# Attention phase rescheduled: separate buffers and earlier slots for the second modulation piece, earlier output-projection weight splits, and swapped probability-transpose copies between the Scalar and Vector engines

A Trainium2 kernel in raw Bass, reviewed for correctness before it was run.

## The reference

~~~python
import jax, jax.numpy as jnp
from jax import lax
import numpy as np
D_MODEL = 1024
BATCH = 1
SEQ = 128
DEPTH = 2
DEC_BATCH = 1
DEC_SEQ = 512
PAST_LEN = 128
GRID_W = 64
N_HEADS = 8
N_KV_HEADS = 2
HEAD_DIM = 64
ROPE_AXIS_DIM = HEAD_DIM // 2
ROPE_THETA = 10000.0
Q_BLOCK = 128
D_ATTN = N_HEADS * HEAD_DIM
D_KV = N_KV_HEADS * HEAD_DIM
CHUNK = 128
N_SGU_GROUPS = 4
SGU_GROUP_DIM = 64
D_SGU = N_SGU_GROUPS * SGU_GROUP_DIM
CONV_WIDTH = 3
N_CONV_GROUPS = 4
D_CONV = 256
D_MIX = D_ATTN + D_SGU + D_CONV
D_IN = D_ATTN + 2 * D_KV + 2 * D_SGU + 3 * D_CONV
N_EXPERT_GROUPS = 4
EXPERTS_PER_GROUP = 4
N_EXPERTS = N_EXPERT_GROUPS * EXPERTS_PER_GROUP
TOP_K_IN_GROUP = 2
D_EXPERT = 256
EPS = 1e-6
kernel_name = 'hybrid_diffusion_parallel_heads_step'
def rms_norm(x, g):
    xf = x.astype(jnp.float32)
    y = xf * lax.rsqrt(jnp.mean(xf * xf, axis=-1, keepdims=True) + EPS)
    return (y * g.astype(jnp.float32)).astype(x.dtype)
def axial_rope_tables(n):
    rows = n // GRID_W
    row = jnp.repeat(jnp.arange(rows, dtype=jnp.float32), GRID_W)
    col = jnp.tile(jnp.arange(GRID_W, dtype=jnp.float32), rows)
    half = ROPE_AXIS_DIM // 2
    inv_freq = 1.0 / (ROPE_THETA ** (jnp.arange(half, dtype=jnp.float32) * 2.0 / ROPE_AXIS_DIM))
    ang = jnp.stack([row[:, None] * inv_freq, col[:, None] * inv_freq], axis=1)
    return jnp.cos(ang), jnp.sin(ang)
def apply_axial_rope(x, cos, sin):
    B, n, H, Dh = x.shape
    xf = x.astype(jnp.float32).reshape(B, n, H, 2, 2, ROPE_AXIS_DIM // 2)
    a = xf[..., 0, :]
    b = xf[..., 1, :]
    cs = cos[None, :, None]
    sn = sin[None, :, None]
    out = jnp.stack([a * cs - b * sn, b * cs + a * sn], axis=-2)
    return out.reshape(B, n, H, Dh).astype(x.dtype)
def block_attention(q, k, v):
    B, L, H, Dh = q.shape
    KV = k.shape[2]
    G = H // KV
    nb = L // Q_BLOCK
    qb = jnp.moveaxis(q.reshape(B, nb, Q_BLOCK, KV, G, Dh), 1, 0)
    scale = Dh ** -0.5
    def one_block(qblk):
        s = jnp.einsum('bqkgd,bmkd->bkgqm', qblk, k).astype(jnp.float32) * scale
        p = jax.nn.softmax(s, axis=-1).astype(v.dtype)
        return jnp.einsum('bkgqm,bmkd->bqkgd', p, v)
    o = lax.map(one_block, qb)
    return jnp.moveaxis(o, 0, 1).reshape(B, L, H * Dh)
def chunk_sgu(u, v, w_s, b_s):
    B, L, C = v.shape
    nc = L // CHUNK
    vr = v.reshape(B, nc, CHUNK, N_SGU_GROUPS, SGU_GROUP_DIM)
    mixed = jnp.einsum('gpq,bnqgc->bnpgc', w_s, vr) + jnp.transpose(b_s)[:, :, None]
    return u * mixed.reshape(B, L, C)
def short_gated_conv(bg, cg, xs, w):
    z = cg * xs
    zp = jnp.pad(z, ((0, 0), (1, 1), (0, 0)))
    conv = zp[:, :-2] * w[0] + zp[:, 1:-1] * w[1] + zp[:, 2:] * w[2]
    return bg * conv
def hierarchical_moe(h, rg_w, rg_b, re_w, re_b, w1, w3, w2):
    B, L, D = h.shape
    t = h.reshape(B * L, D)
    g_logits = (t @ rg_w + rg_b).astype(jnp.float32)
    g_prob = jax.nn.softmax(g_logits, axis=-1)
    g_idx = jnp.argmax(g_logits, axis=-1)
    p_g = jnp.take_along_axis(g_prob, g_idx[:, None], axis=-1)
    e_all = jnp.einsum('td,gde->tge', t, re_w) + re_b
    e_logits = jnp.take_along_axis(e_all, g_idx[:, None, None], axis=1)[:, 0].astype(jnp.float32)
    e_prob = jax.nn.softmax(e_logits, axis=-1)
    top_v, top_i = lax.top_k(e_prob, TOP_K_IN_GROUP)
    top_v = top_v / jnp.sum(top_v, axis=-1, keepdims=True)
    expert_id = g_idx[:, None] * EXPERTS_PER_GROUP + top_i
    weight = (p_g * top_v).astype(t.dtype)
    gates = jnp.sum(jax.nn.one_hot(expert_id, N_EXPERTS, dtype=t.dtype) * weight[..., None], axis=1)
    hid = jax.nn.silu(jnp.einsum('td,edf->tef', t, w1)) * jnp.einsum('td,edf->tef', t, w3)
    out = jnp.einsum('tef,efd->td', hid * gates[:, :, None], w2)
    return out.reshape(B, L, D)
def trunk_layer(x, mod, p, rope, ctx_kv):
    B, L, _ = x.shape
    shift1, scale1, gate1, shift2, scale2, gate2 = jnp.split(mod[:, None, :], 6, axis=-1)
    h = rms_norm(x, p['norm1']) * (1.0 + scale1) + shift1
    proj = h @ p['w_in']
    sizes = (D_ATTN, D_KV, D_KV, D_SGU, D_SGU, D_CONV, D_CONV, D_CONV)
    offs = [int(o) for o in np.cumsum(sizes)[:-1]]
    q, k, v, su, sv, cb, cc, cx = jnp.split(proj, offs, axis=-1)
    q = rms_norm(q.reshape(B, L, N_HEADS, HEAD_DIM), p['q_norm'])
    k = rms_norm(k.reshape(B, L, N_KV_HEADS, HEAD_DIM), p['k_norm'])
    v = v.reshape(B, L, N_KV_HEADS, HEAD_DIM)
    if rope is not None:
        q = apply_axial_rope(q, rope[0], rope[1])
        k = apply_axial_rope(k, rope[0], rope[1])
    if ctx_kv is not None:
        k_all = jnp.concatenate([k, ctx_kv[0]], axis=1)
        v_all = jnp.concatenate([v, ctx_kv[1]], axis=1)
    else:
        k_all, v_all = k, v
    attn = block_attention(q, k_all, v_all)
    sgu = chunk_sgu(su, sv, p['sgu_w'], p['sgu_b'])
    conv = short_gated_conv(cb, cc, cx, p['conv_w'])
    on = p['out_norm']
    merged = jnp.concatenate([
        rms_norm(attn, on[:D_ATTN]),
        rms_norm(sgu, on[D_ATTN:D_ATTN + D_SGU]),
        rms_norm(conv, on[D_ATTN + D_SGU:]),
    ], axis=-1)
    x = x + gate1 * (merged @ p['w_out'])
    h2 = rms_norm(x, p['norm2']) * (1.0 + scale2) + shift2
    x = x + gate2 * hierarchical_moe(h2, p['router_g_w'], p['router_g_b'], p['router_e_w'],
                                     p['router_e_b'], p['moe_w1'], p['moe_w3'], p['moe_w2'])
    return x, k, v
def setup_inputs(seed: int = 0) -> dict:
    key = jax.random.key(seed)
    ks = jax.random.split(key, 32)
    f32 = jnp.float32
    def nrm(k, shape, scale):
        return jax.random.normal(k, shape, f32) * scale
    def gain(k, shape):
        return 1.0 + 0.02 * jax.random.normal(k, shape, f32)
    D = D_MODEL
    return {
        'x_prompt': nrm(ks[0], (BATCH, SEQ, D), 1.0),
        'x_sample': nrm(ks[1], (DEC_BATCH, DEC_SEQ, D), 1.0),
        'cache_k': nrm(ks[2], (DEC_BATCH, DEPTH, PAST_LEN, N_KV_HEADS, HEAD_DIM), 1.0),
        'cache_v': nrm(ks[3], (DEC_BATCH, DEPTH, PAST_LEN, N_KV_HEADS, HEAD_DIM), 0.5),
        'c': nrm(ks[4], (DEC_BATCH, D), 1.0),
        'c_ctx': nrm(ks[5], (D,), 1.0),
        'w_ada': nrm(ks[6], (DEPTH, D, 6 * D), 0.5 * D ** -0.5),
        'b_ada': nrm(ks[7], (DEPTH, 6 * D), 0.02),
        'norm1': gain(ks[8], (DEPTH, D)),
        'w_in': nrm(ks[9], (DEPTH, D, D_IN), D ** -0.5),
        'q_norm': gain(ks[10], (DEPTH, HEAD_DIM)),
        'k_norm': gain(ks[11], (DEPTH, HEAD_DIM)),
        'sgu_w': nrm(ks[12], (DEPTH, N_SGU_GROUPS, CHUNK, CHUNK), CHUNK ** -0.5),
        'sgu_b': gain(ks[13], (DEPTH, N_SGU_GROUPS, CHUNK)),
        'conv_w': nrm(ks[14], (DEPTH, CONV_WIDTH, D_CONV), CONV_WIDTH ** -0.5),
        'out_norm': gain(ks[15], (DEPTH, D_MIX)),
        'w_out': nrm(ks[16], (DEPTH, D_MIX, D), D_MIX ** -0.5),
        'norm2': gain(ks[17], (DEPTH, D)),
        'router_g_w': nrm(ks[18], (DEPTH, D, N_EXPERT_GROUPS), D ** -0.5),
        'router_g_b': nrm(ks[19], (DEPTH, N_EXPERT_GROUPS), 0.01),
        'router_e_w': nrm(ks[20], (DEPTH, N_EXPERT_GROUPS, D, EXPERTS_PER_GROUP), D ** -0.5),
        'router_e_b': nrm(ks[21], (DEPTH, N_EXPERT_GROUPS, EXPERTS_PER_GROUP), 0.01),
        'moe_w1': nrm(ks[22], (DEPTH, N_EXPERTS, D, D_EXPERT), D ** -0.5),
        'moe_w3': nrm(ks[23], (DEPTH, N_EXPERTS, D, D_EXPERT), D ** -0.5),
        'moe_w2': nrm(ks[24], (DEPTH, N_EXPERTS, D_EXPERT, D), D_EXPERT ** -0.5),
        'final_norm': gain(ks[25], (D,)),
    }
def reference(x_prompt, x_sample, cache_k, cache_v, c, c_ctx, w_ada, b_ada, norm1, w_in,
              q_norm, k_norm, sgu_w, sgu_b, conv_w, out_norm, w_out, norm2, router_g_w,
              router_g_b, router_e_w, router_e_b, moe_w1, moe_w3, moe_w2, final_norm):
    def layer_params(l):
        return dict(norm1=norm1[l], w_in=w_in[l], q_norm=q_norm[l], k_norm=k_norm[l],
                    sgu_w=sgu_w[l], sgu_b=sgu_b[l], conv_w=conv_w[l], out_norm=out_norm[l],
                    w_out=w_out[l], norm2=norm2[l], router_g_w=router_g_w[l],
                    router_g_b=router_g_b[l], router_e_w=router_e_w[l], router_e_b=router_e_b[l],
                    moe_w1=moe_w1[l], moe_w3=moe_w3[l], moe_w2=moe_w2[l])
    xp = x_prompt
    ctx_ks = []
    ctx_vs = []
    for l in range(DEPTH):
        mod_ctx = jax.nn.silu(c_ctx)[None, :] @ w_ada[l] + b_ada[l]
        xp, k_l, v_l = trunk_layer(xp, mod_ctx, layer_params(l), None, None)
        ctx_ks.append(k_l)
        ctx_vs.append(v_l)
    y_prompt = rms_norm(xp, final_norm)
    new_cache_k = jnp.stack(ctx_ks, axis=1)
    new_cache_v = jnp.stack(ctx_vs, axis=1)
    cos, sin = axial_rope_tables(x_sample.shape[1])
    xs = x_sample
    for l in range(DEPTH):
        mod_lat = jax.nn.silu(c) @ w_ada[l] + b_ada[l]
        xs, _, _ = trunk_layer(xs, mod_lat, layer_params(l), (cos, sin),
                               (cache_k[:, l], cache_v[:, l]))
    y_sample = rms_norm(xs, final_norm)
    return (y_prompt, y_sample, new_cache_k, new_cache_v)
_drawn_inputs = setup_inputs
def setup_inputs(seed=0):
    import zlib
    import numpy as np
    out = dict(_drawn_inputs(seed))
    spreads = {}
    factors = {'cache_k': 3.337,
     'cache_v': 2.776,
     'norm1': 2.748,
     'q_norm': 8.0,
     'sgu_b': 8.0,
     'out_norm': 3.333,
     'norm2': 4.001,
     'router_g_b': 7.496,
     'router_e_b': 8.0,
     'final_norm': 2.801}
    for name, (base, spread) in spreads.items():
        noise = np.random.default_rng([zlib.crc32(name.encode()), seed]).standard_normal(out[name].shape)
        drawn = base * np.exp(spread * noise) if base else spread * noise
        out[name] = __import__('jax').numpy.asarray(drawn.astype(out[name].dtype))
    for name, factor in factors.items():
        out[name] = (out[name] * factor).astype(out[name].dtype)
    return out
~~~

## The kernel before

This version passed the check below.

Parts that the change does not touch are left out, as marked.

~~~python
from contextlib import ExitStack
import concourse.bass as bass
from concourse import mybir
P = 128
D = 1024
DEPTH = 2
NT = 5
NLT = 4
CTX = 4
TOK = NT * P
KD = D // P
NH, NKV, HD = 8, 2, 64
D_IN = 2048
NG, NE, EPG = 4, 16, 4
F = 256
EPS = 1e-6
U = 2048
N = 512
RAWS = 4
HLS = 3
PAIRS = 2 * TOK
MINB = NE
MAXB = PAIRS // P + NE
LB = MAXB
NOROW = 8192
CACHE, CTXK = 4, 5
NKEY = 6
# ... lines 28 to 32 left out
ALU = mybir.AluOpType
ACT = mybir.ActivationFunctionType
X = mybir.AxisListType.X
STREAM, START = [("ada", 0, n) for n in range(8)], [0]
# ... lines 37 to 41 left out
POS = {u: i for i, u in enumerate(STREAM)}
PER_LAYER = {
# ... lines 44 to 50 left out
    "q_hi": NT, "q_lo": NT, "qT_psum": 2 * NT, "qT": 2 * NT, "scores": NT * NH, "nmax": NT * NH, "prob": NT * NH,
    "pT_psum": NT * NH, "pT": NT * NH, "pv": 4 * NT, "oT": 4 * NT, "oT_psum": 4 * NT,
    "attn_done": 4 * NT, "ss3a": NT, "ss3b": 2 * NT, "rstd3a": NT, "rstd3b": NT, "mrg_ready": 3 * NT, "mT_psum": KD, "mT_hi": 2 * KD, "mT_lo": 2 * KD,
    "gate1_row": 32, "scale2_row": 32, "shift2_row": 32, "gate2_row": 32, "oproj_psum": 2 * NT, "oproj": 2 * NT,
# ... lines 55 to 60 left out
def build(nc, I, O):
    with ExitStack() as ctx:
        def sb(name, shape, dt=F32):
            return ctx.enter_context(nc.sbuf_tensor(name, shape, dt))
        sems = {}
        def sem(name):
            if name not in sems:
                sems[name] = ctx.enter_context(nc.semaphore(name))
            return sems[name]
        modrow = [nc.dram_tensor(f"modrow{l}", [2, 6 * D], F32, kind="Internal").ap() for l in range(DEPTH)]
        h2s = [nc.dram_tensor(f"h2s{l}", [TOK, D], F32, kind="Internal").ap() for l in range(DEPTH)]
        ys = nc.dram_tensor("ys", [MAXB * P, D], F32, kind="Internal").ap()
# ... lines 73 to 83 left out
        tabs = sb("tabs", [P, NT, 2, 2, HD])
        misc = sb("misc", [P, 1280])
        cw = misc[:, 0:768].rearrange("p (w n) -> p w n", w=3)
        sgw = misc[:, 768:1280].rearrange("p (g q) -> p g q", g=4)
        sgb = sb("sgb", [P, 4])
        rw = sb("rw", [P, KD, NG + NE])
# ... lines 90 to 106 left out
        ps = ctx.enter_context(nc.psum_tensor("ps", [P, 8, 512], F32))
        actHk = actH[:, :].rearrange("p (k t) -> p k t", k=KD)
        actLk = actL[:, :].rearrange("p (k t) -> p k t", k=KD)
        kk = actH[:, 0:3072].rearrange("p (c n) -> p c n", c=4)
        pT = [t.rearrange("p (v n) -> p v n", v=NKV) for t in (pool[:, 5120:6400], tabs[:, :, :, :, :].rearrange("p t a b d -> p (t a b d)"))]
        oT = [pool[:, c:c + P] for c in (11520, 11648)]
        qT = actL[:, 0:2048].rearrange("p (b h n) -> p b h n", b=2, h=NH)
# ... lines 114 to 119 left out
        mrg = pool[:, 0:5120].rearrange("p (t n) -> p t n", t=NT)
        aux = pool[:, 5120:10240]
        pbuf = pool[:, 10240:11776]
        kv = pool[:, 11776:13312].rearrange("p (j n) -> p j n", j=NKEY)
# ... lines 124 to 126 left out
        hf = pbuf[:, 0:1280].rearrange("p (b n) -> p b n", b=2)
        sv = aux[:, 0:1280].rearrange("p (t n) -> p t n", t=NT)
        z = aux[:, 1280:2560].rearrange("p (t n) -> p t n", t=NT)
        zp = aux[:, 2560:3840].rearrange("p (t n) -> p t n", t=NT)
        zn = aux[:, 3840:5120].rearrange("p (t n) -> p t n", t=NT)
        sgT = pbuf[:, 1024:1536].rearrange("p (g q) -> p g q", g=4)
        junk3, junk4 = aux[:, 4608:5120], aux[:, 4096:4352]
        prob = pbuf[:, 0:1280].rearrange("p (b n) -> p b n", b=2)
        grow = aux[:, 0:2048].rearrange("p (c n) -> p c n", c=2)
        arow = aux[:, 2048:4096].rearrange("p (c n) -> p c n", c=2)
        n2row = aux[:, 4096:5120]
        h2T = [r.rearrange("p (k n) -> p k n", k=KD) for r in (aux[:, 4096:5120], pool[:, 4096:5120])]
        srow = pool[:, 0:2048].rearrange("p (c n) -> p c n", c=2)
        h2b = pool[:, 2048:4096].rearrange("p (b n) -> p b n", b=2)
        otmp = pool[:, 10240:12288].rearrange("p (b n) -> p b n", b=4)
        junk2 = pool[:, 12288:13312]
        frow = tabs[:, :, :, :, :].rearrange("p t a b d -> p (t a b d)")[:, 0:D]
        piece = [misc[:, 0:N], aux[:, 2560:3072], aux[:, 2560:3072]]
        bpiece = [misc[:, N:2 * N], aux[:, 3072:3584], aux[:, 3072:3584]]
        mraw = [[raw[:, 0, :], raw[:, 1, :], raw[:, 2, :]],
                [raw[:, 3, :], pool[:, 0:2048], pool[:, 2048:4096]]]
        xg = pool[:, 9216:11264].rearrange("p (b n) -> p b n", b=2)
        hid = pool[:, 11264:11776]
        yb = pool[:, 11776:12800]
        yo = (yb, pool[:, 7168:8192])
        rt = pool[:, 11264:13312]
        used = [0]
        def tmp(*shape, dt=F32):
            n = 1
            for s_ in shape:
                n *= s_
# ... lines 158 to 172 left out
        M = tmp(2, NT, NE)
        Mb = tmp(NT, NE, dt=BF16)
        cmp4 = tmp(NE, 4)
        more, incl, base = tmp(1 + NE), tmp(NE), tmp(NE)
        q, eb, qd, own = tmp(10), tmp(10), tmp(10), tmp(10)
        first_, qb = tmp(10), tmp(10, dt=BF16)
        oneb = tmp(10, LB, dt=BF16)
        tl = tmp(10, 2, LB, dt=BF16)
        eb26 = tmp(32)
        one_r = pool[:, 10240:10880].bitcast(BF16).rearrange("p (c n) -> p c n", c=10)
        s_raw = [sem(f"raw_loaded{i}") for i in range(RAWS)]
        flat = ps[:, :, :].rearrange("p b n -> p (b n)")
        ORDER = (CTX, 0, 1, 2, 3)
        none, third = (0,) * NH, (0, 0, 2, 2, 1, 1, 1, 1)
        ADA_AT = none + third + none + third + none
        PIECE_AT = [u for u in range(NT * NH) if ADA_AT[u] and sum(ADA_AT[:u + 1]) % KD == 0]
        W_AT = {36: 8}
        def ada_bank(l, q):
            return 7 if q else 6 if l else 5
        block = ctx.enter_context(nc.Block())
        def at(name, l, n):
            return l * PER_LAYER[name] + n
        def unit_used(eng, i):
            kind, l, n = STREAM[i]
            if kind == "ada":
                eng.wait_ge(sem("ada_read"), at("ada_read", l, n + 1))
            else:
                eng.wait_ge(sem("w_lo"), at("w_lo", l, n + 1))
        def unit_loaded(eng, kind, l, n):
            i = POS[kind, l, n]
            eng.wait_ge(s_raw[i % RAWS], 16 * (i // RAWS + 1))
        def w_read(eng, l, i):
            if i % 2 == 0:
                eng.wait_ge(sem("w_used"), at("w_used", l, i // 2 + 1))
            elif i < 8:
                eng.wait_ge(sem("proj"), at("proj", l, NT * (i // 2 + 1)))
            else:
                eng.wait_ge(sem("oproj_psum"), at("oproj_psum", l, NT * (i // 2 - 3)))
        @block.sync
        def _(sp):
# ... lines 213 to 242 left out
            for l in range(DEPTH):
                for i in range(START[l], START[l + 1]):
                    kind, ll, n = STREAM[i]
                    if i == START[l] + (20 if l == 0 else 12):
# ... lines 247 to 257 left out
                        sp.dma_start(O["new_v"][0, l].rearrange("s h d -> s (h d)"), kv[:, CTXK, P:]).then_inc(sem("out_done"), 16)
                    if l > 0 and i < START[l] + RAWS:
                        sp.wait_ge(sem("moe_split_done"), at("moe_split_done", l - 1, 1))
                        sp.wait_ge(sem(f"y_in{NT - 2}"), 32 * l)
                    elif i >= RAWS:
                        unit_used(sp, i - RAWS)
                    if 3 <= i < 3 + NT:
# ... lines 265 to 356 left out
        def _(pl):
# ... lines 358 to 367 left out
            def link(ins):
                steps[0] += 1
                ins.then_inc(sem("pool_step"), 1)
                pl.wait_ge(sem("pool_step"), steps[0])
            def rstd(src, dst, n, width, ready, count, done):
                pl.wait_ge(ready, count)
                link(pl.tensor_scalar(dst, src, 1.0 / width, EPS, ALU.mult, ALU.add))
                pl.tensor_tensor(dst, dst, nhalf[:, 0:n], ALU.pow).then_inc(done, 1)
            def row(ap):
                return ap.partition_broadcast(P)
            def bias_in(l, q):
                if q == 1:
                    pl.wait_ge(sem("conv_done"), at("conv_done", l, 1))
                elif q == 2:
                    pl.wait_ge(sem("piece_done"), at("piece_done", l, q))
                for j in range(4):
                    c = q * U + j * N
                    pl.dma_start(bpiece[q][32 * j:32 * j + 32, :], I["b_ada"][l, c:c + N].partition_broadcast(32)).then_inc(sem("bias_in"), 16)
            def piece_out(l, q):
                pl.wait_ge(sem("piece_done"), at("piece_done", l, q + 1))
                for j in range(4):
                    c = q * U + j * N
                    pl.dma_start(modrow[l][:, c:c + N], piece[q][32 * j:32 * j + 2, :]).then_inc(sem("piece_out"), 16)
            def rstd1(l):
                for t in range(NT):
                    rstd(stat[:, t:t + 1], stat[:, 8 + t:9 + t], 1, D, sem("ss1"), at("ss1", l, t + 1), sem("rstd1"))
            bias_in(0, 0)
            rstd1(0)
            first = pairs = 0
            for l in range(DEPTH):
                pl.wait_ge(sem("hT_psum"), at("hT_psum", l, KD))
                pl.memset(zp[:, :, :], 0.0).then_inc(sem("zpn_zero"), 1)
                pl.memset(zn[:, :, :], 0.0).then_inc(sem("zpn_zero"), 1)
                for i in range(2 * NT):
                    n = NH if i < NT else NKV
                    c = 8 * (i % 2)
                    rstd(stat[:, 16 + c:16 + c + n], stat[:, 32 + c:32 + c + n], n, HD, sem("ssqk"), at("ssqk", l, i + 1), sem("rqk"))
                tap = lambda w: cw[:, w, :].unsqueeze(1).to_broadcast([P, NT, 256])
                pl.wait_ge(sem("shifted"), at("shifted", l, 96))
                pl.wait_ge(sem("taps_loaded"), at("taps_loaded", l, 32))
                link(pl.tensor_tensor(zp[:, :, :], zp[:, :, :], tap(0), ALU.mult))
                link(pl.tensor_tensor(z[:, :, :], z[:, :, :], tap(1), ALU.mult))
                link(pl.tensor_tensor(zn[:, :, :], zn[:, :, :], tap(2), ALU.mult))
                link(pl.tensor_tensor(z[:, :, :], z[:, :, :], zp[:, :, :], ALU.add))
                link(pl.tensor_tensor(z[:, :, :], z[:, :, :], zn[:, :, :], ALU.add))
                pl.tensor_tensor(mrg[:, :, 768:], mrg[:, :, 768:], z[:, :, :], ALU.mult).then_inc(sem("conv_done"), 1)
                def attn_stats(t):
                    pl.wait_ge(sem("ss3a"), at("ss3a", l, t + 1))
                    c = 32 + 3 * t
                    link(pl.tensor_scalar(stat[:, c:c + 1], stat[:, c:c + 1], 1.0 / 512, EPS, ALU.mult, ALU.add))
                    pl.tensor_tensor(stat[:, c + 16:c + 17], stat[:, c:c + 1], nhalf[:, 0:1], ALU.pow).then_inc(sem("rstd3a"), 1)
                def rest_stats(t):
                    pl.wait_ge(sem("ss3b"), at("ss3b", l, 2 * t + 2))
                    c = 33 + 3 * t
                    link(pl.tensor_scalar(stat[:, c:c + 2], stat[:, c:c + 2], 1.0 / 256, EPS, ALU.mult, ALU.add))
                    pl.tensor_tensor(stat[:, c + 16:c + 18], stat[:, c:c + 2], nhalf[:, 0:2], ALU.pow).then_inc(sem("rstd3b"), 1)
                bias_in(l, 1)
                rest_stats(0)
                attn_stats(0)
                piece_out(l, 1)
                bias_in(l, 2)
                rest_stats(1)
                attn_stats(1)
                rest_stats(2)
                attn_stats(2)
                piece_out(l, 2)
                pl.wait_ge(sem("piece_out"), at("piece_out", l, 128))
                for c in range(2):
                    pl.dma_start(arow[:, c, :], row(modrow[l][c, 4 * D:5 * D])).then_inc(sem("scale2_row"), 16)
                rest_stats(3)
                rest_stats(4)
                attn_stats(3)
                attn_stats(4)
# ... lines 441 to 449 left out
                if l + 1 < DEPTH:
                    bias_in(l + 1, 0)
                for t in range(NT):
                    xs = x[:, t, 0:N]
# ... lines 454 to 498 left out
        def _(act):
# ... lines 500 to 519 left out
            for l in range(DEPTH):
                def split_hi(i):
                    unit_loaded(act, "w", l, i)
                    if i >= HLS:
                        w_read(act, l, i - HLS)
                    act.activation(wH[:, i % HLS, :], raw[:, POS["w", l, i] % RAWS, :], ACT.Copy).then_inc(sem("w_hi"), 1)
                split_hi(0)
                for k in range(KD):
# ... lines 528 to 536 left out
                    act.wait_ge(sem("h_full"), at("h_full", l, 2 * k + 2))
                    act.activation(actHk[:, k, :], hf[:, k % 2, :], ACT.Copy).then_inc(sem("h_hi"), 1)
                    if k == 2:
                        split_hi(1)
                split_hi(2)
                def q_hi(t):
                    act.wait_ge(sem("q_final"), at("q_final", l, ORDER[t] + 1))
                    if t:
                        act.wait_ge(sem("qT_psum"), at("qT_psum", l, 2 * t))
                    act.activation(qhl[:, :, 0, :], mrg[:, ORDER[t], 0:512].rearrange("p (h d) -> p h d", h=NH), ACT.Copy
                                   ).then_inc(sem("q_hi"), 1)
                def keys_out(j):
                    act.wait_ge(sem("kT_psum"), at("kT_psum", l, j + 1))
                    act.activation(kk[:, :, j * P:(j + 1) * P], ps[:, 4 + j % 2, :].rearrange("p (c n) -> p c n", c=4),
                                   ACT.Copy).then_inc(sem("kk"), 1)
                act.wait_ge(sem("params_loaded"), at("params_loaded", l, 15 * 16))
                done = 3
                for gi in range(4 * NT):
                    nb, t = divmod(gi, NT)
                    bank = ps[:, gi % 8, :]
                    if t == 0:
                        while done < min(8, 2 * nb + 4):
                            split_hi(done)
                            done += 1
                    if nb == 3 and t == 0:
                        act.wait_ge(sem("k_final"), at("k_final", l, NT))
                        w_read(act, l, 5)
                        kf = kv[:, :, 0:P].rearrange("p j (v d) -> p j v d", v=NKV)
                        for v in range(NKV):
                            act.activation(kdup[0][:, :, v, :, :], kf[:, :, v, :].unsqueeze(2).to_broadcast([P, NKEY, 2, HD]), ACT.Copy
                                           ).then_inc(sem("k_hi"), 1)
                        act.wait_ge(sem("front_used"), at("front_used", l, 1))
                        q_hi(0)
                        act.wait_ge(sem("sgT_psum"), at("sgT_psum", l, 1))
                        act.activation(sgT[:, :, :].rearrange("p g q -> p (g q)"), ps[:, 6, :], ACT.Copy).then_inc(sem("sgT_ready"), 1)
                        keys_out(0)
                        keys_out(1)
                    act.wait_ge(sem("proj"), at("proj", l, gi + 1))
                    free = sem("proj_read")
                    if nb == 0:
                        act.activation(mrg[:, t, 512:1024], bank, ACT.Square).then_inc(sem("sq"), 1)
                        act.activation(mrg[:, t, 0:512], bank, ACT.Copy).then_inc(free, 1)
                    elif nb == 1:
                        j = t if t < CTX else CTXK
                        act.wait_ge(sem("ssqk"), at("ssqk", l, t + 1))
                        act.activation(mrg[:, t, 768:768 + P], bank[:, 0:P], ACT.Square).then_inc(sem("sq"), 1)
                        act.activation(kv[:, j, :], bank[:, 0:256], ACT.Copy).then_inc(sem("kv_raw"), 1)
                        act.activation(mrg[:, t, 512:768], bank[:, 256:512], ACT.Copy).then_inc(free, 1)
                    elif nb == 2:
                        act.wait_ge(sem("ssqk"), at("ssqk", l, NT + t + 1))
                        act.activation(sv[:, t, :], bank[:, 0:256], ACT.Copy).then_inc(sem("sv_raw"), 1)
                        act.activation(mrg[:, t, 768:1024], bank[:, 256:512], ACT.Copy).then_inc(free, 1)
                    else:
                        act.activation(z[:, t, :], bank[:, 0:256], ACT.Copy).then_inc(free, 1)
                for j in range(2, NKEY):
                    keys_out(j)
                def q_out(t, r):
                    act.wait_ge(sem("qT_psum"), at("qT_psum", l, 2 * t + r + 1))
                    act.activation(qT[:, t % 2, 4 * r:4 * r + 4, :].rearrange("p h n -> p (h n)"), ps[:, 7, :], ACT.Copy
                                   ).then_inc(sem("qT"), 1)
                def oT_out(p):
                    act.wait_ge(sem("pv"), at("pv", l, p + 1))
                    if p >= 2:
                        act.wait_ge(sem("oT_psum"), at("oT_psum", l, p - 1))
                    act.activation(oT[p % 2], ps[:, 6, 0:P], ACT.Copy).then_inc(sem("oT"), 1)
                act.wait_ge(sem("kT_psum"), at("kT_psum", l, NKEY))
                def square(t, a, b, c):
# ... lines 604 to 611 left out
                    if t == 0:
                        act.wait_ge(sem("conv_done"), at("conv_done", l, 1))
                        act.wait_ge(sem("sgu_done"), at("sgu_done", l, 4))
                    else:
                        act.wait_ge(sem("ss3b"), at("ss3b", l, 2 * t))
                    square(t, 512, 768, 33 + 3 * t)
                    act.wait_ge(sem("ss3b"), at("ss3b", l, 2 * t + 1))
                    square(t, 768, 1024, 34 + 3 * t)
                q_out(0, 0)
                q_out(0, 1)
                q_hi(1)
                for u in range(NT * NH + 4):
                    if u % 2 == 0 and 2 <= u < NT * NH + 2:
                        w = u - 2
                        keys = 5 * P if w >= NH else P
                        act.wait_ge(sem("pT_psum"), at("pT_psum", l, w + 1))
                        if w >= 4:
                            act.wait_ge(sem("pv"), at("pv", l, w // 2 - 1))
                        act.activation(pT[w // 2 % 2][:, 0, 0:keys], flat[:, 4 * N:4 * N + keys], ACT.Copy).then_inc(sem("pT"), 1)
                    elif u % 2 and u >= 5:
                        oT_out((u - 5) // 2)
                    if u < NT * NH:
                        t, h = divmod(u, NH)
                        keys = 5 * P if t else P
                        act.wait_ge(sem("nmax"), at("nmax", l, u + 1))
                        if u >= 2:
                            act.wait_ge(sem("pT_psum"), at("pT_psum", l, u - 1))
                        act.activation(prob[:, u % 2, 0:keys], flat[:, 2 * N * (u % 2):2 * N * (u % 2) + keys], ACT.Exp, bias=nmax[:, u % 2:u % 2 + 1],
                            accum_out=rsum[:, u % 16:u % 16 + 1]).then_inc(sem("prob"), 1)
                    if u in W_AT:
                        split_hi(W_AT[u])
                    if u == NLT * NH + 5:
                        rest_squares(NT - 1)
                    if u == NLT * NH + 6:
                        attn_square(NLT - 1)
                    if u % NH == 4 and u > NH:
                        rest_squares(u // NH - 1)
                    if u < NLT * NH:
                        t, h = divmod(u, NH)
                        if h < 2:
                            q_out(t + 1, h)
                        if h == 6 and t:
                            attn_square(t - 1)
                        if h == 2 and t + 2 < NT:
                            q_hi(t + 2)
                attn_square(NT - 1)
                for k in range(KD):
                    act.wait_ge(sem("mT_psum"), at("mT_psum", l, k + 1))
                    on = cols[:, k:k + 1]
                    act.activation(actHk[:, k, 0:512], ps[:, 5 + 2 * (k % 2), :], ACT.Identity, scale=on).then_inc(sem("mT_hi"), 1)
                    act.activation(actHk[:, k, 512:640], ps[:, 6, 0:P], ACT.Identity, scale=on).then_inc(sem("mT_hi"), 1)
                    if k == 1:
                        split_hi(9)
                for i in range(10, 12):
                    split_hi(i)
                act.wait_ge(sem("out_done"), 32 * (l + 1))
                def mean_square(t, half):
                    act.wait_ge(sem("x_attn" if half else "x_half"), at("x_attn" if half else "x_half", l, t + 1))
                    if half or t:
                        act.wait_ge(sem("ss2"), at("ss2", l, NT * half + t))
                    c = t if half else 16 + t
                    act.activation(junk2[:, 0:N], x[:, t, half * N:half * N + N], ACT.Square, scale=D ** -0.5,
                                   accum_out=stat[:, c:c + 1]).then_inc(sem("ss2"), 1)
                def h2_store(t):
                    act.wait_ge(sem("h2"), at("h2", l, t + 1))
                    act.dma_start(h2s[l][t * P:(t + 1) * P, :], h2b[:, t % 2, :]).then_inc(sem(f"h2_stored{t % 2}"), 16)
                def h2T_out(t):
# ... lines 679 to 682 left out
                    act.activation(h2T[t % 2].rearrange("p k n -> p (k n)"), ps[:, b0:b0 + 2, :].rearrange("p b n -> p (b n)"),
                                   ACT.Copy).then_inc(sem("h2T"), 1)
                for t in range(NT):
                    mean_square(t, 0)
# ... lines 687 to 701 left out
                def m_split(i, parity, pair):
                    act.wait_ge(sem(f"m_raw{i}{parity}"), (pair + 1) * (32 if i < 2 else 16))
                    act.activation(wH[:, i, :], mraw[parity][i], ACT.Copy).then_inc(sem(f"m_hi{i}"), 1)
                w_read(act, l, 11)
                m_split(0, 0, pairs)
# ... lines 707 to 712 left out
                def x_hi(h, b):
                    act.wait_ge(sem("m_tx"), b * 2 + h + 1)
                    act.activation(actH[:, N * h:N * h + N], ps[:, 1 + h, :], ACT.Copy).then_inc(sem("m_xh"), 1)
                def silu(b, parity):
                    act.wait_ge(sem("m_w13"), b * 2 + 2)
                    act.activation(hid[:, 0:F], ps[:, 6 * parity, 0:F], ACT.Silu).then_inc(sem("m_sg"), 1)
                def block_body(b, parity, pair, left):
                    m_split(2, parity, pair)
                    act.wait_ge(sem("m_th"), b + 1)
                    act.activation(hTH.rearrange("p k n -> p (k n)"), ps[:, 3, 0:F], ACT.Copy).then_inc(sem("m_hh"), 1)
                    if left >= 2:
                        x_hi(0, b + 2)
# ... lines 725 to 731 left out
                    act.wait_ge(sem(f"m_ys{parity}"), pair * 16 + 16)
                    act.activation(yo[parity], ps[:, 4:6, :].rearrange("p b n -> p (b n)"), ACT.Copy).then_inc(sem("m_y"), 1)
                act.wait_ge(sem("ctl_ready"), at("ctl_ready", l, 1))
                h = act.value_load(ctl[0:1, 0:1], min_val=MINB // 2 - 2, max_val=MAXB // 2 - 2) + 1
# ... lines 736 to 763 left out
        def _(dve):
# ... lines 765 to 770 left out
                return ap.unsqueeze(len(ap.shape)).to_broadcast([*ap.shape, n])
            def mid(ap, n):
                return ap.unsqueeze(1).to_broadcast([P, n, *ap.shape[1:]])
            dve.memset(cpad[:, 2 * KD:], 0.0).then_inc(sem("cpad_zero"), 1)
            dve.wait_ge(sem("consts_loaded"), 48)
            dve.tensor_copy(upper[:, :], rt[:, 0:P]).then_inc(sem("upper_ready"), 1)
            dve.tensor_copy(iota[:, :], rt[:, P:2 * P]).then_inc(sem("upper_ready"), 1)
            dve.memset(ones[:, :], 1.0).then_inc(sem("upper_ready"), 1)
            dve.wait_ge(sem("upper_ready"), 3)
            def piece_add(l, q):
                dve.wait_ge(sem("ada_read"), at("ada_read", l, KD * (q + 1)))
                dve.wait_ge(sem("bias_in"), at("bias_in", l, 64 * (q + 1)))
                if q == 2:
                    dve.wait_ge(sem("piece_out"), at("piece_out", l, 64))
                elif l:
                    dve.wait_ge(sem("piece_out"), at("piece_out", l, 0))
                dve.tensor_tensor(piece[q], ps[:, ada_bank(l, q), :], bpiece[q], ALU.add).then_inc(sem("piece_done"), 1)
            def modc_out(l):
                dve.wait_ge(sem("modc_psum"), at("modc_psum", l, 1))
                for i in range(4):
                    dve.tensor_copy(modc[:, :, :].rearrange("p (j i) c -> p i j c", i=4)[:, i],
                                    ps[:, 7, i * P:(i + 1) * P].rearrange("p (j r) -> p j r", r=32)[:, :, 0:2]).then_inc(sem("modc_in"), 1)
                dve.wait_ge(sem("modc_in"), 4 * (l + 1))
                if l == 0:
                    dve.wait_ge(sem("norm1_loaded"), 16 * DEPTH)
                dve.scalar_tensor_tensor(out=modc[:, KD:, :], in0=modc[:, KD:, :], scalar=1.0,
                                         in1=bc(cols[:, KD * (1 + l):KD * (2 + l)], 2), op0=ALU.add, op1=ALU.mult
# ... lines 798 to 805 left out
            for l in range(DEPTH):
                def split_lo(i):
                    dve.wait_ge(sem("w_hi"), at("w_hi", l, i + 1))
                    dve.tensor_tensor(wL[:, i % HLS, :], raw[:, POS["w", l, i] % RAWS, :], f32(wH[:, i % HLS, :]),
                                      ALU.subtract).then_inc(sem("w_lo"), 1)
                split_lo(0)
                for k in range(KD):
                    dve.wait_ge(sem("h_hi"), at("h_hi", l, k + 1))
                    dve.tensor_tensor(actLk[:, k, :], hf[:, k % 2, :], f32(actHk[:, k, :]), ALU.subtract
                                      ).then_inc(sem("h_lo"), 1)
                    if k == 2:
                        split_lo(1)
                split_lo(2)
                dve.wait_ge(sem("params_loaded"), at("params_loaded", l, 15 * 16))
                link(dve.tensor_scalar(gains[:, 0, :], gains[:, 0, :], float(HD) ** -0.5, None, ALU.mult))
# ... lines 821 to 833 left out
                for gi in range(4 * NT):
                    nb, t = divmod(gi, NT)
                    if t == 0:
                        while done < min(8, 2 * nb + 4):
                            split_lo(done)
                            done += 1
                    if nb == 3 and t == 0:
                        kf = kv[:, :, 0:P].rearrange("p j (v d) -> p j v d", v=NKV)
                        for v in range(NKV):
# ... lines 843 to 846 left out
                    if nb < 2:
                        H = NH if nb == 0 else NKV
                        final = "q_final" if nb == 0 else "k_final"
                        j = t if t < CTX else CTXK
                        W = H * HD
# ... lines 852 to 872 left out
                        dve.wait_ge(sem(final), at(final, l, t + 1))
                    elif nb == 3:
                        dve.wait_ge(sem("proj_read"), at("proj_read", l, gi + 1))
                        dve.tensor_tensor(z[:, t, :], z[:, t, :], ps[:, gi % 8, 256:512], ALU.mult
# ... lines 877 to 903 left out
                    dve.wait_ge(sem("rstd3a"), at("rstd3a", l, t + 1))
                    dve.wait_ge(sem("attn_done"), at("attn_done", l, 4 * t + 4))
                    scale_branch(t, 0)
                q_lo(1)
                for u in range(NT * NH + 4):
                    if u < NT * NH:
                        t, h = divmod(u, NH)
                        keys = 5 * P if t else P
                        dve.wait_ge(sem("scores"), at("scores", l, u + 1))
                        if u >= 2:
                            dve.wait_ge(sem("prob"), at("prob", l, u - 1))
                        dve.tensor_reduce(nmax[:, u % 2:u % 2 + 1], flat[:, 2 * N * (u % 2):2 * N * (u % 2) + keys], X, ALU.max, negate=True).then_inc(sem("nmax"), 1)
                    if u % 2 and 3 <= u < NT * NH + 2:
                        w = u - 2
                        keys = 5 * P if w >= NH else P
                        dve.wait_ge(sem("pT_psum"), at("pT_psum", l, w + 1))
                        if w >= 4:
                            dve.wait_ge(sem("pv"), at("pv", l, w // 2 - 1))
                        dve.tensor_copy(pT[w // 2 % 2][:, 1, 0:keys], flat[:, 4 * N:4 * N + keys]).then_inc(sem("pT"), 1)
                    if u % 2 and u >= 5:
                        pair_out((u - 5) // 2)
                    if u in W_AT:
                        split_lo(W_AT[u])
                    if u >= 16 and u % 8 == 0:
                        normalise_rest(u // 8 - 2)
                        normalise_attn(u // 8 - 2)
                    if u == NT * NH:
                        normalise_rest(NT - 1)
                    if u < NLT * NH:
                        t, h = divmod(u, NH)
                        if h == 2 and t + 2 < NT:
                            q_lo(t + 2)
                    if u in PIECE_AT:
                        piece_add(l, 1 + PIECE_AT.index(u))
                normalise_attn(NT - 1)
                for k in range(KD):
                    dve.wait_ge(sem("mT_hi"), at("mT_hi", l, 2 * k + 2))
                    on = cols[:, k:k + 1]
                    dve.scalar_tensor_tensor(out=actLk[:, k, 0:512], in0=ps[:, 5 + 2 * (k % 2), :], scalar=on, in1=f32(actHk[:, k, 0:512]),
                                             op0=ALU.mult, op1=ALU.subtract).then_inc(sem("mT_lo"), 1)
                    dve.scalar_tensor_tensor(out=actLk[:, k, 512:640], in0=ps[:, 6, 0:P], scalar=on,
                                             in1=f32(actHk[:, k, 512:640]), op0=ALU.mult, op1=ALU.subtract
                                             ).then_inc(sem("mT_lo"), 1)
                    if k == 1:
                        split_lo(9)
                for i in range(10, 12):
                    split_lo(i)
                dve.wait_ge(sem("scale2_row"), at("scale2_row", l, 32))
                dve.wait_ge(sem("norm2_row"), at("norm2_row", l, 16))
                for c in range(2):
                    dve.scalar_tensor_tensor(out=arow[:, c, :], in0=arow[:, c, :], scalar=1.0, in1=n2row,
                                             op0=ALU.add, op1=ALU.mult).then_inc(sem("a2_row"), 1)
                dve.wait_ge(sem("gate1_row"), at("gate1_row", l, 32))
                dve.wait_ge(sem("mT_psum"), at("mT_psum", l, KD))
                for t in range(NT):
                    dve.wait_ge(sem("oproj_psum"), at("oproj_psum", l, t + 1))
                    if t >= 4:
# ... lines 961 to 1137 left out
        def _(pe):
# ... lines 1139 to 1157 left out
            def modc_cols(l):
                pe.wait_ge(sem("piece_done"), at("piece_done", l, 1))
                for i in range(4):
                    m = pe.transpose(ps[:, 7, i * P:(i + 1) * P], piece[0][:, i * P:(i + 1) * P], ident[:, :])
# ... lines 1162 to 1166 left out
            for l in range(DEPTH):
# ... lines 1168 to 1186 left out
                for i in range(8):
                    nb, half = divmod(i, 2)
                    for k in range(4):
# ... lines 1190 to 1206 left out
                        if nb == 3 and kt == 4:
# ... lines 1208 to 1210 left out
                            for g in range(4):
                                m = pe.transpose(ps[:, 6, g * P:(g + 1) * P], sgw[:, g, :], ident[:, :])
                            m.then_inc(sem("sgT_psum"), 1)
                        if nb == 3 and kt in (5, 6):
                            pe.wait_ge(sem("k_lo"), at("k_lo", l, NKV))
# ... lines 1216 to 1235 left out
                for u in range(NT * NH + 4):
# ... lines 1237 to 1249 left out
                    if 2 <= u < NT * NH + 2:
# ... lines 1251 to 1253 left out
                        if w:
                            pe.wait_ge(sem("pT"), at("pT", l, w))
                        for c in range(nk):
                            m = pe.transpose(ps[:, 4 + c // 4, (c % 4) * P:(c % 4) * P + P], prob[:, w % 2, c * P:(c + 1) * P], ident[:, :])
# ... lines 1258 to 1262 left out
                    if u % 2 == 0 and u >= 4:
                        p = u // 2 - 2
                        pe.wait_ge(sem("pT"), at("pT", l, 2 * p + 2))
                        if p:
                            pe.wait_ge(sem("attn_done"), at("attn_done", l, p))
# ... lines 1268 to 1273 left out
                    if u < NLT * NH:
                        t, h = divmod(u, NH)
                        if h < 2:
                            if h == 0 and t:
                                pe.wait_ge(sem("piece_done"), at("piece_done", l, 1 + sum(p_ < u for p_ in PIECE_AT)))
                            q_round(t + 1, h)
                        elif h == 2:
# ... lines 1281 to 1416 left out
def shape_constants():
# ... lines 1418 to 1432 left out
    pcon[:, 30:40] = np.tile(np.arange(NT) * 128 - NOROW, 2)
# ... lines 1434 to 1438 left out
    return {
        "k_ident": np.eye(P, dtype=np.float32),
        "k_iota": np.tile(np.arange(P, dtype=np.float32), (P, 1)),
# ... lines 1442 to 1445 left out
_OUTS = [("y_prompt", (1, 128, 1024)), ("y_sample", (1, 512, 1024)),
         ("new_k", (1, 2, 128, 2, 64)), ("new_v", (1, 2, 128, 2, 64))]
def kernel(**inputs):
# ... lines 1449 to 1453 left out
    for name, a in {**inputs, **shape_constants()}.items():
        a = np.ascontiguousarray(a)
        arrays[f"in_{name}"] = a
        I[name] = nc.dram_tensor(f"in_{name}", a.shape, mybir.dt.from_np(a.dtype), kind="ExternalInput").ap()
    for name, shape in _OUTS:
        O[name] = nc.dram_tensor(f"out_{name}", shape, F32, kind="ExternalOutput").ap()
# ... lines 1460 to 1463 left out
~~~

## The change

The change makes the modulation pieces 1 and 2 independent by moving piece 1 and its bias into the spent `sgw` columns of `misc`. Its bias load can then start once the `sgw` transposes are done, and its matmuls run in the first attention tile instead of the second. Weight split 8 moves to u = 33 of the attention loop and split 9 moves into that loop at u = 37, so split 9 no longer interrupts the merge transposes. The even and odd probability-transpose copies swap engines, so that the Vector engine does not do a copy and `pair_out` in the same trip.

~~~diff
--- before.py
+++ after.py
@@ -140,10 +140,10 @@
         h2b = pool[:, 2048:4096].rearrange("p (b n) -> p b n", b=2)
         otmp = pool[:, 10240:12288].rearrange("p (b n) -> p b n", b=4)
         junk2 = pool[:, 12288:13312]
         frow = tabs[:, :, :, :, :].rearrange("p t a b d -> p (t a b d)")[:, 0:D]
-        piece = [misc[:, 0:N], aux[:, 2560:3072], aux[:, 2560:3072]]
-        bpiece = [misc[:, N:2 * N], aux[:, 3072:3584], aux[:, 3072:3584]]
+        piece = [misc[:, 0:N], misc[:, 768:1280], aux[:, 2560:3072]]
+        bpiece = [misc[:, N:2 * N], misc[:, 768:1280], aux[:, 3072:3584]]
         mraw = [[raw[:, 0, :], raw[:, 1, :], raw[:, 2, :]],
                 [raw[:, 3, :], pool[:, 0:2048], pool[:, 2048:4096]]]
         xg = pool[:, 9216:11264].rearrange("p (b n) -> p b n", b=2)
         hid = pool[:, 11264:11776]
@@ -183,11 +183,11 @@
         s_raw = [sem(f"raw_loaded{i}") for i in range(RAWS)]
         flat = ps[:, :, :].rearrange("p b n -> p (b n)")
         ORDER = (CTX, 0, 1, 2, 3)
         none, third = (0,) * NH, (0, 0, 2, 2, 1, 1, 1, 1)
-        ADA_AT = none + third + none + third + none
+        ADA_AT = (0, 0, 1, 1, 1, 1, 2, 2) + none + third + none + none
         PIECE_AT = [u for u in range(NT * NH) if ADA_AT[u] and sum(ADA_AT[:u + 1]) % KD == 0]
-        W_AT = {36: 8}
+        W_AT = {33: 8, 37: 9}
         def ada_bank(l, q):
             return 7 if q else 6 if l else 5
         block = ctx.enter_context(nc.Block())
         def at(name, l, n):
@@ -376,11 +376,11 @@
             def row(ap):
                 return ap.partition_broadcast(P)
             def bias_in(l, q):
                 if q == 1:
+                    pl.wait_ge(sem("sgT_psum"), at("sgT_psum", l, 1))
+                elif q == 2:
                     pl.wait_ge(sem("conv_done"), at("conv_done", l, 1))
-                elif q == 2:
-                    pl.wait_ge(sem("piece_done"), at("piece_done", l, q))
                 for j in range(4):
                     c = q * U + j * N
                     pl.dma_start(bpiece[q][32 * j:32 * j + 32, :], I["b_ada"][l, c:c + N].partition_broadcast(32)).then_inc(sem("bias_in"), 16)
             def piece_out(l, q):
@@ -401,8 +401,9 @@
                 for i in range(2 * NT):
                     n = NH if i < NT else NKV
                     c = 8 * (i % 2)
                     rstd(stat[:, 16 + c:16 + c + n], stat[:, 32 + c:32 + c + n], n, HD, sem("ssqk"), at("ssqk", l, i + 1), sem("rqk"))
+                bias_in(l, 1)
                 tap = lambda w: cw[:, w, :].unsqueeze(1).to_broadcast([P, NT, 256])
                 pl.wait_ge(sem("shifted"), at("shifted", l, 96))
                 pl.wait_ge(sem("taps_loaded"), at("taps_loaded", l, 32))
                 link(pl.tensor_tensor(zp[:, :, :], zp[:, :, :], tap(0), ALU.mult))
@@ -420,13 +421,12 @@
                     pl.wait_ge(sem("ss3b"), at("ss3b", l, 2 * t + 2))
                     c = 33 + 3 * t
                     link(pl.tensor_scalar(stat[:, c:c + 2], stat[:, c:c + 2], 1.0 / 256, EPS, ALU.mult, ALU.add))
                     pl.tensor_tensor(stat[:, c + 16:c + 18], stat[:, c:c + 2], nhalf[:, 0:2], ALU.pow).then_inc(sem("rstd3b"), 1)
-                bias_in(l, 1)
+                bias_in(l, 2)
                 rest_stats(0)
+                piece_out(l, 1)
                 attn_stats(0)
-                piece_out(l, 1)
-                bias_in(l, 2)
                 rest_stats(1)
                 attn_stats(1)
                 rest_stats(2)
                 attn_stats(2)
@@ -620,17 +620,17 @@
                 q_out(0, 0)
                 q_out(0, 1)
                 q_hi(1)
                 for u in range(NT * NH + 4):
-                    if u % 2 == 0 and 2 <= u < NT * NH + 2:
+                    if u % 2 and u >= 5:
+                        oT_out((u - 5) // 2)
+                    if u % 2 and 3 <= u < NT * NH + 2:
                         w = u - 2
                         keys = 5 * P if w >= NH else P
                         act.wait_ge(sem("pT_psum"), at("pT_psum", l, w + 1))
                         if w >= 4:
                             act.wait_ge(sem("pv"), at("pv", l, w // 2 - 1))
-                        act.activation(pT[w // 2 % 2][:, 0, 0:keys], flat[:, 4 * N:4 * N + keys], ACT.Copy).then_inc(sem("pT"), 1)
-                    elif u % 2 and u >= 5:
-                        oT_out((u - 5) // 2)
+                        act.activation(pT[w // 2 % 2][:, 1, 0:keys], flat[:, 4 * N:4 * N + keys], ACT.Copy).then_inc(sem("pT"), 1)
                     if u < NT * NH:
                         t, h = divmod(u, NH)
                         keys = 5 * P if t else P
                         act.wait_ge(sem("nmax"), at("nmax", l, u + 1))
@@ -659,10 +659,8 @@
                     act.wait_ge(sem("mT_psum"), at("mT_psum", l, k + 1))
                     on = cols[:, k:k + 1]
                     act.activation(actHk[:, k, 0:512], ps[:, 5 + 2 * (k % 2), :], ACT.Identity, scale=on).then_inc(sem("mT_hi"), 1)
                     act.activation(actHk[:, k, 512:640], ps[:, 6, 0:P], ACT.Identity, scale=on).then_inc(sem("mT_hi"), 1)
-                    if k == 1:
-                        split_hi(9)
                 for i in range(10, 12):
                     split_hi(i)
                 act.wait_ge(sem("out_done"), 32 * (l + 1))
                 def mean_square(t, half):
@@ -779,11 +777,9 @@
             dve.wait_ge(sem("upper_ready"), 3)
             def piece_add(l, q):
                 dve.wait_ge(sem("ada_read"), at("ada_read", l, KD * (q + 1)))
                 dve.wait_ge(sem("bias_in"), at("bias_in", l, 64 * (q + 1)))
-                if q == 2:
-                    dve.wait_ge(sem("piece_out"), at("piece_out", l, 64))
-                elif l:
+                if l:
                     dve.wait_ge(sem("piece_out"), at("piece_out", l, 0))
                 dve.tensor_tensor(piece[q], ps[:, ada_bank(l, q), :], bpiece[q], ALU.add).then_inc(sem("piece_done"), 1)
             def modc_out(l):
                 dve.wait_ge(sem("modc_psum"), at("modc_psum", l, 1))
@@ -912,15 +908,15 @@
                         dve.wait_ge(sem("scores"), at("scores", l, u + 1))
                         if u >= 2:
                             dve.wait_ge(sem("prob"), at("prob", l, u - 1))
                         dve.tensor_reduce(nmax[:, u % 2:u % 2 + 1], flat[:, 2 * N * (u % 2):2 * N * (u % 2) + keys], X, ALU.max, negate=True).then_inc(sem("nmax"), 1)
-                    if u % 2 and 3 <= u < NT * NH + 2:
+                    if u % 2 == 0 and 2 <= u < NT * NH + 2:
                         w = u - 2
                         keys = 5 * P if w >= NH else P
                         dve.wait_ge(sem("pT_psum"), at("pT_psum", l, w + 1))
                         if w >= 4:
                             dve.wait_ge(sem("pv"), at("pv", l, w // 2 - 1))
-                        dve.tensor_copy(pT[w // 2 % 2][:, 1, 0:keys], flat[:, 4 * N:4 * N + keys]).then_inc(sem("pT"), 1)
+                        dve.tensor_copy(pT[w // 2 % 2][:, 0, 0:keys], flat[:, 4 * N:4 * N + keys]).then_inc(sem("pT"), 1)
                     if u % 2 and u >= 5:
                         pair_out((u - 5) // 2)
                     if u in W_AT:
                         split_lo(W_AT[u])
@@ -943,10 +939,8 @@
                                              op0=ALU.mult, op1=ALU.subtract).then_inc(sem("mT_lo"), 1)
                     dve.scalar_tensor_tensor(out=actLk[:, k, 512:640], in0=ps[:, 6, 0:P], scalar=on,
                                              in1=f32(actHk[:, k, 512:640]), op0=ALU.mult, op1=ALU.subtract
                                              ).then_inc(sem("mT_lo"), 1)
-                    if k == 1:
-                        split_lo(9)
                 for i in range(10, 12):
                     split_lo(i)
                 dve.wait_ge(sem("scale2_row"), at("scale2_row", l, 32))
                 dve.wait_ge(sem("norm2_row"), at("norm2_row", l, 16))
~~~

## The check

The check is the build for the chip, then a run in the instruction-level simulator with its race detector on. The run must end, and the outputs must be finite and agree with the reference within bounds. The ways it can end:

A. it passes
B. a data race: two accesses to the same memory (SBUF, PSUM or DRAM) that nothing orders, a PSUM bank conflict among them
C. a semaphore race: a wait that different increments can meet, or an increment or clear that is not ordered with a wait and can change what the wait sees
D. deadlock or hang: instructions wait on each other for ever, whether the build finds the cycle, the simulator stops, or the run times out
E. NaN or inf turns up in an output or on the way
F. wrong values: finite, but they differ from the reference by more than the check allows
G. a read of memory that was never written or still holds another tile's data, or an access out of bounds
H. the build refuses the kernel: no space, an operand or instruction that the hardware rules do not allow, or a check of the builder such as low-precision accumulation
I. the chip stops the program with an error

## The review, before the run

**pT copies.** The Vector engine now takes even w (u = 2..40) and ScalarE takes odd w (u = 3..41), which is 20 + 20 = 40 increments, matching `"pT": NT * NH`. PE waits `at("pT", l, w)` before refilling banks 4 and 5, so the two engines alternate strictly. Reuse of a pT buffer is still guarded by `pv` at `w // 2 - 1`. Safe.

**ScalarE order.** On odd u, `oT_out` (pv from PE trip u-1) precedes the pT copy (transpose from PE trip u). At u=5, pv 0 needs only pT 2, from DVE u=2 and ScalarE u=3. No cycle found.

**Weight splits.** Split 9 goes to slot 0, last held by w6, and `w_read(l, 6)` covers that. The stream appears to place the ada units before w8..w11, so consumption order is unchanged. Safe as far as shown.

**Bank 7.** ADA sums are 8 at u=7 and 16 at u=23, so `PIECE_AT = [7, 23]`. PE at u=8 waits `piece_done` 2 before `q_round` reuses the bank. The ada matmuls at u=2 must follow `q_out(1, 1)`. That ordering is in omitted lines and worked for the same position within tiles 1 and 3.

**misc[:, 768:1280].** `bias_in(l, 1)` overwrites `sgw` after `sgT_psum`, which follows the last transpose that reads it. The tap columns 0:768 are disjoint. The in-place add is elementwise. The next layer's `bias_in(l + 1, 0)` touches 512:1024, but only after the pool's `piece_out` 128 wait. Safe.

**aux[:, 2560:3584].** Piece 2 and its bias reuse the `zp` area after `conv_done`. `arow` is loaded after `piece_out` 128. Safe.

**piece_out.** The intermediate wait at 64 is gone from `piece_add`. The visible waits are only for whole layers, so mixing pieces 1 and 2 does no harm there. An omitted consumer waiting at 64 would be a problem.

**bias_in (least trust).** All three pieces share one semaphore, 64 per piece. `piece_add(l, 1)` waits `at("bias_in", l, 64 * (q + 1))`, which is 128 above the layer's base.

Before, `bias_in(l, 2)` began with `pl.wait_ge(sem("piece_done"), at("piece_done", l, q))`. Its DMAs therefore started only after the Vector engine had passed the 128 wait and done the add. That line protected the shared buffer, and it also kept the counts of the two groups apart.

Now `bias_in(l, 1)` is issued before the conv, and `bias_in(l, 2)` is issued after the pool's own `conv_done`. Conv waits on `shifted` and `taps_loaded`. Neither these nor the conv ops are shown to wait for the first group's DMAs or for the Vector engine's u=7 wait. Eight DMAs can thus be outstanding against one wait:
- The base is 64.
- The first group can add 64.
- The second group can add 64.
- The wait needs 128.

Early increments of group 2 can bring the count to 128 with part of the piece 1 bias missing. The add would then read bytes that a DMA is still writing.

Using the same queue is no remedy. The Trainium skill's page "DMA: Bandwidth & Descriptors" says completion on one issuing engine is not FIFO, and asks for one semaphore per in-flight slot. The kernel follows that rule elsewhere: `raw_loaded{i}`, `h2_stored{t % 2}`, `m_raw{i}{parity}`.

In simulated time the conv probably lets group 1 finish first, so the values would likely be right. The race detector judges ordering, though, and this wait can be met by unordered increments already in layer 0.

**Deadlock.** The pool's earlier wait on `sgT_psum` does not depend on later pool work. PE now needs ada 12 at u=6, and the omitted sync block at that stream position seems to wait only on pre-attention work.

**Numerics.** Copies move between engines with the same data and fp32 type. No change expected.

Chances: A 13%, B 8%, C 70%, D 4%, E 1%, F 2%, G 1%, H 1%, I 0%.

Forecast: C

## The result

The version failed with a semaphore race.

~~~text
SemaphoreRace: DVE (I-3272) waits for semaphore $146 bias_in >= 128, which can be met by Pool (I-910) (incremented it to 80), Pool (I-911) (incremented it to 96), Pool (I-912) (incremented it to 112), Pool (I-913) (incremented it to 128) and also by Pool (I-928) (incremented it to 144), Pool (I-929) (incremented it to 160), Pool (I-930) (incremented it to 176), Pool (I-931) (incremented it to 192): on hardware the wait may pass after either.
~~~

## The repair

A later version passed the same check. Against the failing version:

~~~diff
--- before.py
+++ after.py
@@ -416,21 +416,21 @@
                     pl.wait_ge(sem("ss3a"), at("ss3a", l, t + 1))
                     c = 32 + 3 * t
                     link(pl.tensor_scalar(stat[:, c:c + 1], stat[:, c:c + 1], 1.0 / 512, EPS, ALU.mult, ALU.add))
                     pl.tensor_tensor(stat[:, c + 16:c + 17], stat[:, c:c + 1], nhalf[:, 0:1], ALU.pow).then_inc(sem("rstd3a"), 1)
                 def rest_stats(t):
                     pl.wait_ge(sem("ss3b"), at("ss3b", l, 2 * t + 2))
                     c = 33 + 3 * t
                     link(pl.tensor_scalar(stat[:, c:c + 2], stat[:, c:c + 2], 1.0 / 256, EPS, ALU.mult, ALU.add))
                     pl.tensor_tensor(stat[:, c + 16:c + 18], stat[:, c:c + 2], nhalf[:, 0:2], ALU.pow).then_inc(sem("rstd3b"), 1)
+                piece_out(l, 1)
                 bias_in(l, 2)
                 rest_stats(0)
-                piece_out(l, 1)
                 attn_stats(0)
                 rest_stats(1)
                 attn_stats(1)
                 rest_stats(2)
                 attn_stats(2)
                 piece_out(l, 2)
                 pl.wait_ge(sem("piece_out"), at("piece_out", l, 128))
                 for c in range(2):
                     pl.dma_start(arow[:, c, :], row(modrow[l][c, 4 * D:5 * D])).then_inc(sem("scale2_row"), 16)
~~~

## Why

**The fault.** All three bias loads of a layer count on one semaphore. `bias_in` issues four DMAs, each ending in `.then_inc(sem("bias_in"), 16)`, so each piece adds 64. In layer 0, piece 0 brings the count to 64, piece 1 to 128 and piece 2 to 192.

The Vector engine adds the bias of piece 1 in `piece_add(0, 1)`. With `ADA_AT` starting `(0, 0, 1, 1, 1, 1, 2, 2)`, its sum reaches 8 at u = 7 and 16 at u = 23. `PIECE_AT` is therefore [7, 23], and `piece_add(0, 1)` runs in trip u = 7. Its wait is `at("bias_in", l, 64 * (q + 1))`, which is 128.

That wait means "piece 1 has landed" only if no load of piece 2 can count while a load of piece 1 is still outstanding. Two things gave that order before the change:
- `bias_in(l, 2)` itself began with `pl.wait_ge(sem("piece_done"), at("piece_done", l, q))`.
- It stood after `piece_out(l, 1)`, whose first line waits for `piece_done` at `q + 1` = 2.

The Vector engine gives that second `piece_done` only on the add, after passing the 128 wait.

The change removed both. The q = 2 branch now waits for `conv_done`, which the Pool engine's own conv increments. `piece_out(l, 1)` now stands below `bias_in(l, 2)` and `rest_stats(0)`. The Pool engine thus issues group 1 before the conv and group 2 after it. Nothing between the two depends on the Vector engine's 128 wait or on the completion of group 1.

The message has exactly these numbers. I-910 to I-913 raise the count from 64 to 128, which is group 1. I-928 to I-931 raise it from 128 to 192, which is group 2. In this run group 1 counted first, but nothing enforces that. Early increments of group 2 can also bring the count to 128, with part of the piece 1 bias still outstanding.

**The repair.** It moves one line, `piece_out(l, 1)`, back in front of `bias_in(l, 2)`. The Pool engine then waits for the second `piece_done` before it issues any load of piece 2. When group 2 starts, the 128 wait has already passed, and only group 1 can have met it. This is a cure: the order is real and no wait value was altered. The 192 wait of `piece_add(l, 2)` was not in question: in layer 0 it needs all twelve loads, and `bias_in(l + 1, 0)` comes after `piece_out(l, 2)`, which waits for the third `piece_done`.

Nothing else in the repair changes. The move also puts `rest_stats(0)` behind piece 1. That costs no progress in code order: ScalarE reaches `rest_squares(0)` at u = 12, while piece 1 is added at u = 7, and the repaired version passed.

The lines that give piece 1 its own buffer in `misc[:, 768:1280]`, the weight splits at 33 and 37, and the swapped pT copies stayed as they were, so they are not part of the fault.

**What stays open.** The repair gives up loading the bias of piece 2 before piece 1 is done. A semaphore per piece would keep that overlap (not run). The message names layer 0 only; layer 1 has the same structure, but no run of the failing version shows its outcome.

## On a chip

It could do harm: the Trainium skill's page "DMA: Bandwidth & Descriptors" reports stale reads on trn2 when two DMAs in flight share one semaphore, because the later DMA's increments fill the earlier one's count. Here the add of piece 1 could read `bpiece[1]` before its last bytes land and give wrong modulation values. The code puts the conv between the two groups, so this may be rare; no chip run is shown.

## The review in hindsight

The review was right and named the same wait. The deciding step was to take the removed line, `pl.wait_ge(sem("piece_done"), at("piece_done", l, q))`, and ask what it did besides protecting the shared buffer: it "also kept the counts of the two groups apart". The review then counted 64 + 64 + 64 against 128 and checked that `conv_done` gives no order against the Vector engine.

One real gap: it credited the old order to that line alone. `piece_out(l, 1)` also stood before `bias_in(l, 2)` in the old code and carries a wait for the same `piece_done` value, so deleting the line would not have been enough. Moving `piece_out(l, 1)` below `bias_in(l, 2)` was the other half, and it is where the repair acts. The review's own `piece_out` paragraph looked only at the `piece_out` semaphore and not at the wait at the head of that function.

## What to carry to other kernels

When two transfers that shared a buffer get separate buffers, the wait that is removed may also have kept their counts apart on a shared semaphore. List every threshold on that semaphore, and show that each increment belonging to a later group can be issued only after the wait for the earlier group has passed, or after its issuer is ordered behind the completion of the whole earlier group. Issue order on one engine's DMA queue does not count as proof. A helper that begins with a wait also orders what its engine issues after it, so moving its call can remove an ordering just as deleting a wait does.
